# A change to a kernel

A Trainium2 kernel in raw Bass. Each change is traced through the code before it is run; then its result is given, and at the end why.

## The inputs

From the reference program:

~~~python
D_MODEL = 1024
BATCH = 1
SEQ = 256
DEPTH = 2
D_MIX = D_MODEL
D_ATTN = D_MIX // 2
D_CONV = D_MIX - D_ATTN
N_HEADS = 4
QK_NOPE = 128
QK_ROPE = 64
V_HEAD = D_ATTN // N_HEADS
Q_LORA = 256
KV_LORA = 128
CONV_WIDTH = 3
D_IN = Q_LORA + KV_LORA + QK_ROPE + 3 * D_CONV
ROPE_BASE = 10000.0
Q_BLOCK = 128
D_FF = 2816
N_EXPERTS = 8
TOP_K = 2
D_FF_EXPERT = 3584
N_DENSE = (DEPTH + 1) // 2
N_MOE = DEPTH // 2
RMS_EPS = 1e-6
LN_EPS = 1e-5
DEEPNORM_ALPHA = (2 * DEPTH) ** 0.25
DEEPNORM_BETA = (8 * DEPTH) ** -0.25
ADA_INIT_SCALE = 0.1
kernel_name = "hybrid_mla_shortconv_moe_deepnorm_adaln"
_drawn_inputs = setup_inputs
def setup_inputs(seed: int = 0) -> dict:
    key = jax.random.key(seed)
    ks = iter(jax.random.split(key, 32))
    nrm = lambda shape, std: jax.random.normal(next(ks), shape, jnp.float32) * std
    gain = lambda shape: 1.0 + nrm(shape, 0.01)
    L = DEPTH
    x = nrm((BATCH, SEQ, D_MODEL), 1.0)
    c = nrm((BATCH, D_MODEL), 1.0)
    positions = (jnp.arange(SEQ, dtype=jnp.int32)[None, :]
                 + jax.random.randint(next(ks), (BATCH, 1), 0, 1024, dtype=jnp.int32))
    b_ada = nrm((L, 6, D_MODEL), 0.01)
    b_ada = b_ada.at[:, 2].add(1.0).at[:, 5].add(1.0).reshape(L, 6 * D_MODEL)
    return {
        "x": x,
        "c": c,
        "positions": positions,
        "w_in": nrm((L, D_MODEL, D_IN), D_MODEL ** -0.5),
        "q_norm_g": gain((L, Q_LORA)),
        "kv_norm_g": gain((L, KV_LORA)),
        "w_uq": nrm((L, Q_LORA, N_HEADS * (QK_NOPE + QK_ROPE)), Q_LORA ** -0.5),
        "w_ukv": nrm((L, KV_LORA, N_HEADS * (QK_NOPE + V_HEAD)), KV_LORA ** -0.5),
        "conv_w": nrm((L, CONV_WIDTH, D_CONV), CONV_WIDTH ** -0.5),
        "mix_norm_g": gain((L, D_MIX)),
        "w_o": nrm((L, D_MIX, D_MODEL), D_MIX ** -0.5 * DEEPNORM_BETA),
        "w_ada": nrm((L, D_MODEL, 6 * D_MODEL), D_MODEL ** -0.5 * ADA_INIT_SCALE),
        "b_ada": b_ada,
        "ln1_g": gain((L, D_MODEL)),
        "ln1_b": nrm((L, D_MODEL), 0.01),
        "ln2_g": gain((L, D_MODEL)),
        "ln2_b": nrm((L, D_MODEL), 0.01),
        "ffn_w_gate": nrm((N_DENSE, D_MODEL, D_FF), D_MODEL ** -0.5),
        "ffn_w_up": nrm((N_DENSE, D_MODEL, D_FF), D_MODEL ** -0.5),
        "ffn_w_down": nrm((N_DENSE, D_FF, D_MODEL), D_FF ** -0.5 * DEEPNORM_BETA),
        "moe_router_w": nrm((N_MOE, D_MODEL, N_EXPERTS), D_MODEL ** -0.5),
        "moe_router_b": nrm((N_MOE, N_EXPERTS), 0.01),
        "moe_w_gate": nrm((N_MOE, N_EXPERTS, D_MODEL, D_FF_EXPERT), D_MODEL ** -0.5),
        "moe_w_up": nrm((N_MOE, N_EXPERTS, D_MODEL, D_FF_EXPERT), D_MODEL ** -0.5),
        "moe_w_down": nrm((N_MOE, N_EXPERTS, D_FF_EXPERT, D_MODEL), D_FF_EXPERT ** -0.5 * DEEPNORM_BETA),
    }
def setup_inputs(seed=0):
    import zlib
    import numpy as np
    out = dict(_drawn_inputs(seed))
    spreads = {}
    factors = {'q_norm_g': 6.894,
     'kv_norm_g': 8.0,
     'mix_norm_g': 8.0,
     'ln1_g': 2.713,
     'ln2_g': 3.415,
     'moe_router_b': 31.567,
     'ln2_b': 2.863}
    for name, (base, spread) in spreads.items():
        noise = np.random.default_rng([zlib.crc32(name.encode()), seed]).standard_normal(out[name].shape)
        drawn = base * np.exp(spread * noise) if base else spread * noise
        out[name] = __import__('jax').numpy.asarray(drawn.astype(out[name].dtype))
    for name, factor in factors.items():
        out[name] = (out[name] * factor).astype(out[name].dtype)
    return out
~~~

## The kernel

This version passes the check below. Parts that the changes do not touch are left out, as marked.

~~~python
from contextlib import ExitStack
import numpy as np
import concourse.bass as bass
from concourse import mybir
F32 = mybir.dt.float32
F32R = mybir.dt.float32r
I32 = mybir.dt.int32
ALU = mybir.AluOpType
ACT = mybir.ActivationFunctionType
AX_X = mybir.AxisListType.X
P = 128
D = 1024
KC = D // P
T = 256
TT = T // P
L = 2
# ... lines 17 to 20 left out
D_CONV = 512
CC = D_CONV // P
# ... lines 23 to 39 left out
UNIT = 1024
# ... lines 41 to 57 left out
BANK7 = [("ada", 0, 0, 0), "params", ("ada", 0, 1, 0)]
# ... lines 59 to 70 left out
MIX_FIRST, MIX_LATE = ((4, 5, 6, 7), (9,)), ((8, 9), (10, 11))
def split2pi():
    parts, rest = [], TWO_PI
    for bits in (8, 9, 9):
        scale = 2.0 ** (bits - 1 - np.floor(np.log2(abs(rest))))
        part = float(np.floor(rest * scale) / scale)
# ... lines 77 to 84 left out
def trunk(nc, a, out):
    with ExitStack() as ctx:
        def sb(name, shape, dt=F32, stack=ctx):
            return stack.enter_context(nc.sbuf_tensor(name, shape, dt))
        sems = {}
        def sem(name):
            sems[name] = ctx.enter_context(nc.semaphore(name))
            return sems[name]
        ps = ctx.enter_context(nc.psum_tensor("ps", [P, 8, 512], F32))
# ... lines 94 to 99 left out
        x_sb = sb("x_sb", [P, TT, D], stack=x_both)
        x_both.close()
        sb("x_first", [P, D])
        e_hi5 = sb("e_hi5", [P, D], F32R)
# ... lines 104 to 111 left out
        hx_hi0 = sb("hx_hi0", [P, KC // 2, T], F32R)
# ... lines 113 to 117 left out
        hx_lo0 = sb("hx_lo0", [P, KC // 2, T], F32R)
# ... lines 119 to 122 left out
        before = sb("before", [P, P])
# ... lines 124 to 197 left out
        late = ExitStack()
        qn_t = sb("qn_t", [P, HEADS, T], stack=late)
        kn_t = sb("kn_t", [P, HEADS, T], stack=late)
# ... lines 201 to 218 stand in the diff
        sb("half_pad", [P, HALF_PAD], stack=ff)
        w_hi = sb("w_hi", [P, SRING, UNIT], F32R, ff)
# ... lines 221 to 230 left out
        ff.close()
# ... lines 232 to 237 left out
        f_hi += [hx_lo0[:, :, :].rearrange("p c t -> p (c t)"), hx_hi1[:, :, :].rearrange("p c t -> p (c t)")]
        e_hi = [w_hi[:, k, :] for k in range(SRING)]
        e_hi += [hx_lo0[:, :, :].rearrange("p c t -> p (c t)"), e_hi5[:, :]]
# ... lines 241 to 251 left out
        bank7_full, bank7_free = sem("bank7_full"), sem("bank7_free")
# ... lines 253 to 266 left out
        score_mm, max_ready, exp_ready, prob_ready = (sem("score_mm"), sem("max_ready"), sem("exp_ready"),
                                                      sem("prob_ready"))
        pt_mm, pt_ready = sem("pt_mm"), sem("pt_ready")
# ... lines 270 to 275 stand in the diff
        hidt_mm, hid_hi_ready, hid_lo_ready = sem("hidt_mm"), sem("hid_hi_ready"), sem("hid_lo_ready")
        hid_hi_half, hid_lo_half = sem("hid_hi_half"), sem("hid_lo_half")
        logit_mm, rel_ready, expo_ready, chosen_ready = (sem("logit_mm"), sem("rel_ready"), sem("expo_ready"),
# ... lines 279 to 298 left out
        def load_ada(l, n):
            k = ADA_ORDER.index(("ada", l, n))
            src, parts = strip_src(l, n), 2 if k < EARLY else 1
            loads.append((("ada", l, n), [(q * SLOT // parts, (q + 1) * SLOT // parts, 4 // parts,
                                           src[:, q * 4 // parts:(q + 1) * 4 // parts, :]) for q in range(parts)],
                          (bank7_full, BANK7.index(("ada", l, n // 2, 0)) + 1) if k < EARLY else (ada_summed, k + 1)))
# ... lines 305 to 349 left out
        def slot_of(name):
            return raw[place_of[name]][:, :]
        def low_of(name):
            return low[place_of[name]][:, :]
        def wait_load(eng, name):
            eng.wait_ge(slot_full[place_of[name]], full_at[name])
# ... lines 356 to 382 left out
        def prm_col(l, name, k=0, n=1):
            base = PRM_AT[name] + l * dict(SMALL)[name] + k
            return prm[:, base:base + n]
        block = ctx.enter_context(nc.Block())
        @block.sync
        def _(sp):
# ... lines 389 to 432 left out
            for t in range(TT):
                for half in range(2):
                    cols = slice(half * 512, (half + 1) * 512)
                    sp.wait_ge(x_ready, TT * (2 * L - 1) + 2 * t + half + 1)
# ... lines 437 to 439 left out
        def _(pool):
# ... lines 441 to 460 left out
            count = [0]
            def link(ins):
# ... lines 463 to 468 stand in the diff
            link(pool.tensor_tensor(cnt[:, 1, E:], cnt[:, 2, E:], cnt[:, 2, E - 4:2 * E - 4], ALU.add))
            link(pool.tensor_tensor(rank[:, :], cnt[:, 1, E:], cnt[:, 0, E:], ALU.subtract))
            for r in range(OVER):
# ... lines 472 to 510 left out
        def _(act):
# ... lines 512 to 516 left out
            def ada_init(k):
# ... lines 518 to 523 left out
                else:
                    act.activation(ada_acc[:, k % 2, :], ada_bias[:, :], ACT.Copy, scale=ident[:, k:k + 1]).then_inc(ada_set, 1)
            def drain_ada(l, vec, part=0):
                use = bank7(("ada", l, vec, part))
                act.wait_ge(bank7_full, use + 1)
                if vec in GATES:
                    act.activation((gate1 if vec == 2 else gate2)[:, part * 512:(part + 1) * 512], ps[:, 7, :],
                                   ACT.Copy).then_inc(bank7_free, 1)
                elif (l, vec) in TURNED:
                    row = {0: 0, 1: 1, 3: 2}[vec]
                    for c in range(4):
                        block = ps[:, 7, c * P:(c + 1) * P]
                        e = act.activation(block, block, ACT.Copy, accum_out=modc[:, l, row, 4 * part + c:4 * part + c + 1])
                    e.then_inc(bank7_free, 1)
                else:
                    row = {0: 0, 1: 1, 3: 2, 4: 3}[vec]
                    one = vec in (1, 4)
                    act.activation(modc[:, l, row, :], ps[:, 7, 0:KC], ACT.Identity,
                                   bias=ones[:, 0:1] if one else eps[:, 2:3]).then_inc(bank7_free, 1)
                k = l * VECS + vec
                if part == ada_parts(l, vec) - 1 and k + 2 < L * VECS:
                    ada_init(k + 2)
            def modulate(v, l, row, last, t):
                if v == 0:
                    act.wait_ge(bank7_free, bank7(last) + 1)
                    shift, scale = modc[:, l, row, :], modc[:, l, row + 1, :]
                else:
                    act.wait_ge(fold_ready, v)
                    shift, scale = modf[:, v, 0, :], modf[:, v, 1, :]
                tok = slice(t * P, (t + 1) * P)
                for c in range(KC) if v >= 1 and t == 0 else ACT_C:
                    act.wait_ge(xt_mm, TT * KC * v + KC * t + (c | 3) + 1)
                    act.activation(h_t[:, c, tok], ps[:, XT_BANK[v][t] + c // 4, (c % 4) * P:(c % 4 + 1) * P], ACT.Identity,
                                   scale=scale[:, c:c + 1], bias=shift[:, c:c + 1]).then_inc(ht_ready, 1)
# ... lines 558 to 566 left out
            act.dma_start(ada_bias[0:L * VECS, :], a["b_ada"].rearrange("l (v n) -> (l v) n", n=D)).then_inc(bias_loaded, 16)
# ... lines 568 to 575 left out
            for name, rows in SMALL:
                src = a[name].rearrange("l j (k p) -> (l j k) p" if name == "conv_w" else "l (k p) -> (l k) p", p=P)
                act.dma_start(prm_rows[PRM_AT[name]:PRM_AT[name] + L * rows, :], src).then_inc(prm_loaded, 16)
# ... lines 579 to 581 left out
            drain_ada(0, 0)
            act.wait_ge(bank7_full, bank7("params") + 1)
            act.activation(prm[:, :], ps[:, 7, 0:PRM], ACT.Copy).then_inc(bank7_free, 1)
            drain_ada(0, 1)
            def mixer(l):
# ... lines 587 to 594 left out
                def unit(n):
# ... lines 596 to 600 left out
                    act.activation(w_mix[:, n % MRING, :], slot_of(name)[:, at:at + UNIT], ACT.Copy).then_inc(mix_hi, 1)
                def halve(b):
# ... lines 603 to 606 left out
                    act.activation(hx_hi[b][:, :, :], h_t[:, 4 * b:4 * b + 4, :], ACT.Copy).then_inc(hx_hi_ready, 1)
# ... lines 608 to 623 left out
                act.activation(rms[:, 1, :], ssq[:, 1, :], ACT.Sqrt, scale=1.0 / KV_LORA, bias=eps[:, 0:1]).then_inc(rms_ready, 1)
# ... lines 625 to 627 left out
                act.activation(gb_t[:, :, :].rearrange("p c t -> p (c t)"), ps[:, 0:2, :].rearrange("p b n -> p (b n)"),
                               ACT.Copy).then_inc(gb_ready, 1)
# ... lines 630 to 632 left out
                act.activation(gc_t[:, :, :].rearrange("p c t -> p (c t)"), ps[:, 2:4, :].rearrange("p b n -> p (b n)"),
                               ACT.Copy).then_inc(gc_ready, 1)
# ... lines 635 to 640 left out
                act.activation(kr_t[:, :, :].rearrange("p a t -> p (a t)"), ps[:, 6, :], ACT.Copy).then_inc(znt_ready, 1)
                unit(11)
                ln_rows(2 * l)
                if l == 0:
                    drain_ada(0, 2, 0)
                else:
                    drain_ada(1, 4)
                act.wait_ge(qn_mm, l + 1)
                act.activation(qn_t[:, :, :].rearrange("p c t -> p (c t)"), ps[:, 2:4, :].rearrange("p b n -> p (b n)"),
                               ACT.Copy).then_inc(qn_ready, 1)
                if l == 0:
                    drain_ada(0, 2, 1)
                act.wait_ge(kn_mm, l + 1)
                act.activation(kn_t[:, :, :].rearrange("p c t -> p (c t)"), ps[:, 4:6, :].rearrange("p b n -> p (b n)"),
                               ACT.Copy).then_inc(kn_ready, 1)
                act.wait_ge(v_mm, l + 1)
                act.activation(v_sb[:, :, :], ps[:, 0:2, :], ACT.Copy).then_inc(v_ready, 1)
                if l == 0:
                    drain_ada(0, 3)
                act.wait_ge(conv_ready, l + 1)
                act.activation(sq[:, :, :], cv[:, :, :], ACT.Square).then_inc(conv_sq, 1)
                for t in range(TT):
                    act.wait_ge(max_ready, TT * l + t + 1)
                    p = p0 if t == 0 else p1
                    for h in range(HEADS):
                        e = act.activation(p[:, h, :], p[:, h, :], ACT.Exp, scale=SCALE, bias=nmx[:, t, h:h + 1],
# ... lines 667 to 669 left out
                act.activation(gstd[:, 0, :], ps[:, 7, 0:TT], ACT.Sqrt, scale=1.0 / D_CONV,
                               bias=eps[:, 0:1]).then_inc(bank7_free, 1)
                def conv_rows(t, half, bank):
                    return act.activation(yv[:, t, half * 512:(half + 1) * 512], ps[:, bank, :], ACT.Copy,
                                          scale=grr[:, 0, t:t + 1])
# ... lines 675 to 677 left out
                act.wait_ge(yc_mm, 3 * l + 1)
                conv_rows(0, 0, 0)
                conv_rows(0, 1, 1).then_inc(yc_ready, 1)
                act.wait_ge(pt_mm, 3 * l + 1)
# ... lines 682 to 693 stand in the diff
                act.activation(gstd[:, 1, :], ps[:, 7, 0:TT], ACT.Sqrt, scale=1.0 / 512,
                               bias=eps[:, 0:1]).then_inc(bank7_free, 1)
# ... lines 696 to 705 stand in the diff
                    act.wait_ge(slot_full[moe_slot(m)], moe_full(i, m))
                act.wait_ge(unit_used, i * E_UNITS + (FF_UNITS + k - ERING + 1))
                act.activation(e_hi[k % ERING], raw[moe_slot(m)][:, (k % 4) * UNIT:(k % 4 + 1) * UNIT],
                               ACT.Copy).then_inc(unit_hi, 1)
# ... lines 710 to 717 left out
            def ff_hid(s):
# ... lines 719 to 721 left out
                act.activation(hid_hi[:, :].rearrange("p (f n) -> p f n", f=4), hid, ACT.Copy).then_inc(hid_hi_ready, 1)
            def ff_unit(name, lo, u):
# ... lines 724 to 727 left out
                act.activation(f_hi[u % ERING], slot_of(name)[:, lo:lo + UNIT], ACT.Copy).then_inc(unit_hi, 1)
            def drain_ff_ada(i):
                l, n = FF_ADA[i][1:]
                if n % 2:
                    for part in range(ada_parts(l, n // 2)):
                        drain_ada(l, n // 2, part)
# ... lines 734 to 738 left out
            act.activation(h_hi[:, 0:4, :], h_t[:, 0:4, :], ACT.Copy).then_inc(h_hi_ready, 1)
            act.wait_ge(ht2_ready, HT2[1] + 4)
            act.activation(h_hi[:, 4:8, :], h_t[:, 4:8, :], ACT.Copy).then_inc(h_hi_ready, 1)
            for k in range(4):
                ff_unit(("gu", 1), k * UNIT, k)
            for s in range(FF_STEPS + 1):
                u = ff_first_unit(s)
                if s < FF_STEPS:
                    for k in range(4):
                        if s >= 2:
                            ff_unit(("gu", s), k * UNIT, u + k)
# ... lines 750 to 754 left out
                if s >= 1:
                    for k in range(2):
                        ff_unit(("dn", s - 1), k * UNIT, u + k)
# ... lines 758 to 764 left out
            mixer(1)
            for k in range(2, 4):
# ... lines 767 to 776 stand in the diff
            act.wait_ge(rel_ready, 1)
            act.activation(expo[:, :, :], expo[:, :, :], ACT.Exp).then_inc(expo_ready, 1)
            def gathered(i):
                act.wait_ge(xg_mm, i + 4)
                for c in range(KC // 2):
                    e = act.activation(xg[:, c, :], ps[:, 5, c * P:(c + 1) * P], ACT.Identity,
                                       scale=modf[:, 3, 1, c:c + 1], bias=modf[:, 3, 0, c:c + 1])
                e.then_inc(xg_ready, 1)
                act.wait_ge(xg_ready, i + 2)
                act.activation(xg_hi[:, 0:KC // 2, :], xg[:, 0:KC // 2, :], ACT.Copy).then_inc(xg_hi_ready, 1)
            for n, (k, bank) in enumerate(((0, FIRST_BANKS[0]), (2, FIRST_BANKS[2]))):
                act.wait_ge(xg_mm, k + 1)
                for c in (2 * k, 2 * k + 1):
                    e = act.activation(xg[:, c, :], ps[:, bank, (c % 2) * P:(c % 2 + 1) * P], ACT.Identity,
                                       scale=modf[:, 3, 1, c:c + 1], bias=modf[:, 3, 0, c:c + 1])
                e.then_inc(xg_ready, 1)
                act.wait_ge(xg_ready, n + 1)
                act.activation(xg_hi[:, 2 * k:2 * k + 2, :], xg[:, 2 * k:2 * k + 2, :], ACT.Copy).then_inc(xg_hi_ready, 1)
            def turned(i, part):
                act.wait_ge(xg_mm, i + 4)
                for c in range(4 * part, 4 * part + 4):
                    e = act.activation(xg[:, c, :], ps[:, 5 + c // 4, (c % 4) * P:(c % 4 + 1) * P], ACT.Identity,
                                       scale=modf[:, 3, 1, c:c + 1], bias=modf[:, 3, 0, c:c + 1])
                if part == 1:
                    e.then_inc(xg_ready, 1)
            def turned_hi(i):
                act.wait_ge(xg_ready, i + 2)
                act.activation(xg_hi, xg, ACT.Copy).then_inc(xg_hi_ready, 1)
            def item(i, head, tail):
# ... lines 806 to 821 left out
                for k in range(HEAD if head else 0, E_UNITS + HEAD):
# ... lines 823 to 826 left out
                    for what, j in after.get(k, ()):
# ... lines 828 to 837 left out
                        elif what == "first_half":
                            act.wait_ge(hidt_mm, i * E_STEPS + (j + 1))
                            act.activation(hid_hi[:, 0:T], ps[:, 2, 0:T], ACT.Copy).then_inc(hid_hi_half, 1)
                        elif what == "second_half":
                            act.wait_ge(unit_used, i * E_UNITS + (FF_UNITS + E_UNITS - 4))
                            act.wait_ge(hid_lo_half, i + 1)
                            act.activation(hid_hi[:, T:], ps[:, 2, T:], ACT.Copy).then_inc(hid_hi_ready, 1)
                        elif what == "rows_out":
# ... lines 846 to 848 left out
                            for half in range(2):
                                if tail:
                                    act.activation(y_out[:, half * 512:(half + 1) * 512], ps[:, 3 + half, :],
                                                   ACT.Copy).then_inc(y_ready, 1)
                                else:
                                    act.wait_ge(gated_ready, (i - E + 1) * 2 + half + 1)
                                    act.activation(y_hi[half], y_gated[:, half * 512:(half + 1) * 512].rearrange(
                                        "p (f n) -> p f n", f=4), ACT.Copy).then_inc(y_ready, 1)
                        else:
                            act.wait_ge(hidt_mm, i * E_STEPS + (j + 1))
                            act.activation(hid_hi[:, :], ps[:, 2, :], ACT.Copy).then_inc(hid_hi_ready, 1)
# ... lines 860 to 873 left out
            act.activation(meanvar[:, 1, 0:1], meanvar[:, 1, 0:1], ACT.Copy, scale=-1.0 / D).then_inc(mean_ready, 1)
# ... lines 875 to 879 left out
            act.activation(std[:, 1:2], meanvar[:, 1, 1:2], ACT.Sqrt, scale=1.0 / D, bias=eps[:, 1:2]).then_inc(std_ready, 1)
        @block.vector
        def _(dve):
# ... lines 883 to 910 left out
            def ada(l, n):
                ada_part(l, n, 0, 4)
            def modulate(v, l, row, last, t):
                if v == 0:
                    dve.wait_ge(bank7_free, bank7(last) + 1)
                    shift, scale = modc[:, l, row, :], modc[:, l, row + 1, :]
                else:
                    shift, scale = modf[:, v, 0, :], modf[:, v, 1, :]
                tok = slice(t * P, (t + 1) * P)
                for c in DVE_C:
                    dve.wait_ge(xt_mm, TT * KC * v + KC * t + (c | 3) + 1)
                    dve.tensor_scalar(h_t[:, c, tok], ps[:, XT_BANK[v][t] + c // 4, (c % 4) * P:(c % 4 + 1) * P],
                                      scale[:, c:c + 1], shift[:, c:c + 1], ALU.mult, ALU.add).then_inc(ht2_ready, 1)
            def fold(v):
# ... lines 925 to 927 left out
                scale = modc[:, l, row + 1, :]
# ... lines 929 to 985 left out
            def mixer(l, behind):
# ... lines 987 to 989 left out
                def unit(n):
                    name, at, g = mix_weight(l, n)
                    dve.wait_ge(mix_hi, g + 1)
                    dve.tensor_tensor(low_of(name)[:, at:at + UNIT], slot_of(name)[:, at:at + UNIT],
                                      w_mix[:, n % MRING, :].bitcast(F32), ALU.subtract).then_inc(mix_lo, 1)
                def halve(b):
                    dve.wait_ge(hx_hi_ready, 2 * l + b + 1)
                    dve.tensor_tensor(hx_lo[b][:, :, :], h_t[:, 4 * b:4 * b + 4, :], hx_hi[b][:, :, :].bitcast(F32),
                                      ALU.subtract).then_inc(hx_lo_ready, 1)
# ... lines 999 to 1006 left out
                late = [(n, c) for n in MIX_LATE[l] for c in range(4)]
# ... lines 1008 to 1042 left out
                for c in range(CC):
                    dve.tensor_scalar(cv[:, c, :], cu[:, c, 2:], prm_col(l, "conv_w", 2 * CC + c), None, ALU.mult).then_inc(dve_order, 1)
# ... lines 1045 to 1053 left out
                for j in (1, 0):
                    dve.wait_ge(dve_order, count[0])
                    for c in range(CC):
                        dve.scalar_tensor_tensor(cv[:, c, :], cu[:, c, j:j + T], prm_col(l, "conv_w", j * CC + c),
                                                 cv[:, c, :], ALU.mult, ALU.add).then_inc(dve_order, 1)
# ... lines 1059 to 1063 left out
                dve.tensor_tensor(cv[:, :, :], cv[:, :, :], gb_t[:, :, :], ALU.mult).then_inc(conv_ready, 1)
                dve.wait_ge(conv_ready, l + 1)
                for c in range(CC):
                    ins = dve.tensor_scalar(cv_t[:, c, :], cv[:, c, :], prm_col(l, "mix_norm_g", 4 + c), None, ALU.mult)
# ... lines 1068 to 1074 left out
                sums(late, 1)
                dve.wait_ge(score_mm, TT * l + 2)
                s1 = ps[:, 4:6, :].rearrange("p b (h s) -> p (b h) s", h=2)
                dve.tensor_copy(p1[:, :, 0:P], s1[:, :, 0:P])
                link(dve.tensor_tensor(p1[:, :, P:T], s1[:, :, P:T], mask, ALU.add))
                link(dve.tensor_reduce(mx[:, 1, :], p1[:, :, :], AX_X, ALU.max))
                dve.tensor_scalar(nmx[:, 1, :], mx[:, 1, :], -SCALE, None, ALU.mult).then_inc(max_ready, 1)
                for t in range(TT):
                    dve.wait_ge(exp_ready, TT * l + t + 1)
                    link(dve.reciprocal(rden[:, t, :], den[:, t, :]))
                    p = p0 if t == 0 else p1
# ... lines 1086 to 1088 left out
                    if t == 0:
                        sums(late, 1)
                dve.wait_ge(bank7_free, bank7(("ssq_conv", l)) + 1)
                dve.reciprocal(grr[:, 0, :], gstd[:, 0, :]).then_inc(grr_ready, 1)
                sums(late, 1)
# ... lines 1094 to 1097 left out
                    link(dve.tensor_tensor(yv[:, t, :], yv[:, t, :], gate1[:, :], ALU.mult))
                    link(dve.scalar_tensor_tensor(yv[:, t, :], x_sb[:, t, :], ALPHA, yv[:, t, :], ALU.mult, ALU.add))
                if l >= 1:
# ... lines 1101 to 1112 stand in the diff
                conv_part(1)
                dve.wait_ge(bank7_free, bank7(("ssq_attn", l)) + 1)
                link(dve.reciprocal(grr[:, 1, :], gstd[:, 1, :]))
                def gated(t, half, cols):
                    if t == 0 and half == 1:
                        behind(1)
                    dve.wait_ge(ya_mm, 2 * TT * l + 2 * t + half + 1)
# ... lines 1120 to 1131 left out
            def ff_unit(name, lo, u):
                dve.wait_ge(unit_hi, u + 1)
                dve.tensor_tensor(low_of(name)[:, lo:lo + UNIT], slot_of(name)[:, lo:lo + UNIT],
                                  f_hi[u % ERING].bitcast(F32), ALU.subtract).then_inc(unit_lo, 1)
# ... lines 1136 to 1139 left out
            def hidden_lo(n, value):
                dve.wait_ge(hid_hi_ready, n + 1)
                dve.tensor_tensor(hid_lo[:, :].rearrange("p (f n) -> p f n", f=4), value,
                                  hid_hi[:, :].bitcast(F32).rearrange("p (f n) -> p f n", f=4),
                                  ALU.subtract).then_inc(hid_lo_ready, 1)
            dve.wait_ge(x_loaded, 16 * TT)
            mixer(0, lambda t: None)
            for half in range(2):
                c0 = slice(4 * half, 4 * half + 4)
                dve.wait_ge(h_hi_ready, half + 1)
                dve.tensor_tensor(h_lo[:, c0, :], h_t[:, c0, :], h_hi[:, c0, :].bitcast(F32),
                                  ALU.subtract).then_inc(h_lo_ready, 1)
# ... lines 1152 to 1174 left out
            dve.wait_ge(bank7_free, bank7(("ada", 0, 5, 1)) + 1)
# ... lines 1176 to 1189 left out
            def moe_lo(i, k):
                m = k // 4
                dve.wait_ge(unit_hi, i * E_UNITS + (FF_UNITS + k + 1))
                part = slice((k % 4) * UNIT, (k % 4 + 1) * UNIT)
                dve.tensor_tensor(low[moe_slot(m)][:, part], raw[moe_slot(m)][:, part],
                                  e_hi[k % ERING].bitcast(F32), ALU.subtract).then_inc(unit_lo, 1)
# ... lines 1196 to 1199 left out
            for ap in (pads[:], cnt[:]):
                dve.memset(ap, 0.0)
# ... lines 1202 to 1208 stand in the diff
            for t in range(TT):
                ins = dve.max(top[:, t, :], logit[:, t, :])
# ... lines 1211 to 1228 left out
            for t in range(TT):
                ins = dve.tensor_scalar(expo[:, t, :], logit[:, t, :], top[:, t, 0:1], None, ALU.subtract)
# ... lines 1231 to 1253 left out
            for n, (k, bank) in enumerate(((1, FIRST_BANKS[1]), (3, FIRST_BANKS[3]))):
# ... lines 1255 to 1264 left out
                dve.tensor_tensor(xg_lo[:, other, :], xg[:, other, :], xg_hi[:, other, :].bitcast(F32),
                                  ALU.subtract).then_inc(xg_lo_ready, 1)
                dve.wait_ge(xg2_hi, n + 1)
                dve.tensor_tensor(xg_lo[:, pair, :], xg[:, pair, :], xg_hi[:, pair, :].bitcast(F32),
                                  ALU.subtract).then_inc(xg_lo_ready, 1)
            def gathered(i):
# ... lines 1271 to 1282 left out
                dve.tensor_tensor(xg_lo[:, half, :], xg[:, half, :], xg_hi[:, half, :].bitcast(F32),
                                  ALU.subtract).then_inc(xg_lo_ready, 4)
# ... lines 1285 to 1288 left out
            def item(i, head, tail):
# ... lines 1290 to 1305 left out
                for k in range(HEAD if head else 0, E_UNITS + HEAD):
# ... lines 1307 to 1310 left out
                    for what, j in after.get(k, ()):
# ... lines 1312 to 1318 left out
                        elif what == "turned_lo":
                            dve.wait_ge(xg_hi_ready, i + 3)
                            dve.tensor_tensor(xg_lo, xg, xg_hi.bitcast(F32), ALU.subtract).then_inc(xg_lo_ready, 4)
                        elif what == "first_half":
                            dve.wait_ge(hid_hi_half, i + 1)
                            dve.tensor_tensor(hid_lo[:, 0:T], ps[:, 2, 0:T], hid_hi[:, 0:T].bitcast(F32),
                                              ALU.subtract).then_inc(hid_lo_half, 1)
                        elif what == "second_half":
                            dve.wait_ge(hid_hi_ready, i * E_STEPS + (FF_STEPS + j + 1))
                            dve.tensor_tensor(hid_lo[:, T:], ps[:, 2, T:], hid_hi[:, T:].bitcast(F32),
                                              ALU.subtract).then_inc(hid_lo_ready, 1)
# ... lines 1330 to 1346 left out
                def gated_lo(half):
                    dve.wait_ge(y_ready, i * 2 + (half + 1))
                    dve.tensor_tensor(y_lo[half], y_gated[:, half * 512:(half + 1) * 512].rearrange("p (f n) -> p f n", f=4),
                                      y_hi[half].bitcast(F32), ALU.subtract).then_inc(y_lo_ready, 1)
# ... lines 1351 to 1369 left out
            def code_rows(part):
# ... lines 1371 to 1378 left out
                elif part == 1:
                    dve.tensor_reduce(code_max[:, :], y_code[:, :, :], AX_X, ALU.max)
                    link(dve.tensor_reduce(code_sum[:, :], y_code[:, :, :], AX_X, ALU.add))
                    dve.tensor_tensor(code_sum[:, :], code_sum[:, :], code_max[:, :], ALU.subtract)
# ... lines 1383 to 1387 left out
                else:
                    dve.tensor_reduce(y_share[:, 0, :], y_part[:, :, :], AX_X, ALU.add)
                    link(dve.tensor_reduce(y_share[:, 1, :], in_first[:, :, :], AX_X, ALU.add))
                    dve.tensor_tensor(y_share[:, 1, :], y_share[:, 1, :], y_share[:, 0, :], ALU.subtract)
# ... lines 1392 to 1395 left out
            def add_rows(t, part):
# ... lines 1397 to 1403 left out
                    m = dve.scalar_tensor_tensor(y_first[t], y_second[t], y_share[:, 1, t:t + 1], y_first[t], ALU.mult, ALU.add)
                elif part == 2:
                    m = dve.tensor_tensor(y_first[t], y_first[t], gate2[:, :], ALU.mult)
# ... lines 1407 to 1412 stand in the diff
                item(i, True, True)
            dve.wait_ge(plan_ready, 1)
            n_items = dve.value_load(plan_i[0:1, 0:1], min_val=E, max_val=ITEMS)
            dve.wait_ge(bank7_free, len(BANK7))
# ... lines 1417 to 1422 left out
            def finish():
# ... lines 1424 to 1430 left out
                dve.wait_ge(ln_loaded, 32 * 2 * L)
                for t in range(TT):
                    if t == 0:
                        dve.wait_ge(var_ready, TT * (2 * L - 1) + 1)
                    else:
                        dve.wait_ge(mean_ready, 1)
                    dve.scalar_tensor_tensor(yv[:, t, :], x_res[:, t, :], meanvar[:, t, 0:1], ln_g[:, :],
                                             (ALU.subtract, ALU.add)[t], ALU.mult).then_inc(z_ready, 1)
                    dve.wait_ge(std_ready, TT * (2 * L - 1) + t + 1)
# ... lines 1440 to 1453 left out
        def _(pe):
            def use_bank7(use):
                k = bank7(use)
                if k >= 1:
                    pe.wait_ge(bank7_free, k)
            def ada(l, vec, part=0):
                k = l * VECS + vec
                use_bank7(("ada", l, vec, part))
                acc = ada_acc[:, k % 2, :]
                if 2 * k < EARLY:
                    pe.wait_ge(c_ready, 1)
                    rows = [n for n in (2 * vec, 2 * vec + 1) if n in PE_ROWS]
                    for n in rows:
                        wait_load(pe, ("ada", l, n))
                        w = slot_of(("ada", l, n))[:, 3 * D:4 * D]
                        for c in range(KC):
                            pe.matmul(ps[:, 7, c:c + 1], w[:, c * P:(c + 1) * P], c_act[:, 4 * (n % 2) + 3:4 * (n % 2) + 4],
                                      start=(n == rows[0] and c == 0), stop=False, skip_group_check=True)
                    pe.wait_ge(ada_summed, 2 * (k + 1))
                    for c in range(KC):
                        m = pe.matmul(ps[:, 7, c:c + 1], acc[:, c * P:(c + 1) * P], ones[:, 0:1],
                                      start=False, stop=True, skip_group_check=True)
                    m.then_inc(bank7_full, 1)
                    return
                pe.wait_ge(ada_summed, 2 * (k + 1))
                if (l, vec) in TURNED:
                    for c in range(4):
                        at = (4 * part + c) * P
                        m = pe.transpose(ps[:, 7, c * P:(c + 1) * P], acc[:, at:at + P], ident[:, :])
                elif vec in GATES:
                    m = pe.matmul(ps[:, 7, :], ones[:, :], acc[:, part * 512:(part + 1) * 512], start=True, stop=True)
                else:
                    for c in range(KC):
                        m = pe.matmul(ps[:, 7, c:c + 1], acc[:, c * P:(c + 1) * P], ones[:, 0:1], start=True, stop=True)
                m.then_inc(bank7_full, 1)
            def warm(n, bank, l):
                pe.wait_ge(bank7_free, bank7(("ada", l, 2, 0)) + 1)
                for _ in range(n):
                    pe.matmul(ps[:, bank, :], ident[:, :], gate1[:, 0:512], start=True, stop=True)
# ... lines 1493 to 1516 left out
            def three(o, x_hi, x_lo, hi, lo, first, last):
                pe.matmul(o, x_lo, hi, start=first, stop=False, skip_group_check=True)
                pe.matmul(o, x_hi, lo, start=False, stop=False, skip_group_check=True)
                return pe.matmul(o, x_hi, hi, start=False, stop=last, skip_group_check=True)
            def mixer(l):
# ... lines 1522 to 1611 left out
                pe.wait_ge(conv_sq, l + 1)
# ... lines 1613 to 1621 left out
                oc = slot_of(("oc", l)).rearrange("p (c n) -> p c n", c=4)
                def conv_rows(t, half, bank):
                    for c in range(CC):
                        m = pe.matmul(ps[:, bank, :], cv_t[:, c, t * P:(t + 1) * P], oc[:, c, half * 512:(half + 1) * 512],
                                      start=(c == 0), stop=(c == CC - 1))
                    return m
                conv_rows(0, 0, 0)
                conv_rows(0, 1, 1).then_inc(yc_mm, 1)
                for t, bank, s in ((0, 2, 0), (1, 4, 0), (1, 5, 1)):
                    pe.wait_ge(prob_ready, TT * l + t + 1)
                    for h in range(HEADS):
                        m = pe.transpose(ps[:, bank, h * P:(h + 1) * P], (p0, p1)[t][:, h, s * P:(s + 1) * P], ident[:, :])
                    m.then_inc(pt_mm, 1)
                conv_rows(1, 0, 3).then_inc(yc_mm, 1)
# ... lines 1636 to 1643 left out
                conv_rows(1, 1, 6).then_inc(yc_mm, 1)
                pe.wait_ge(attn_sq, 2 * (l + 1))
                use_bank7(("ssq_attn", l))
                for t in range(TT):
                    for c in range(HEADS):
# ... lines 1649 to 1659 stand in the diff
                            pe.wait_ge(yc_ready, 3 * l + 2)
# ... lines 1661 to 1674 stand in the diff
                for f in range(2):
                    for c in range(KC):
                        pe.wait_ge(*chunk_ready(1, t, c))
# ... lines 1678 to 1680 left out
            def ff_rows(s, what, bank):
                for k in range(2):
# ... lines 1683 to 1685 left out
                    at = (2 * what + k) * UNIT
                    lo = low_of(("gu", s))[:, at:at + UNIT].rearrange("p (c n) -> p c n", c=4)
                    for f in range(2):
                        for c in range(4):
                            cc, cols = 4 * k + c, slice(f * P, (f + 1) * P)
                            m = three(ps[:, bank, f * T:(f + 1) * T], hi[:, c, cols], lo[:, c, cols],
# ... lines 1692 to 1694 left out
            def ff_down(s):
                pe.wait_ge(hid_lo_ready, s + 1)
                last = s == FF_STEPS - 1
                def part(f, t, half):
                    u = (FF_UNITS - 2 if last else ff_first_unit(s + 1) + 4) + f
                    pe.wait_ge(unit_lo, u + 1)
                    x = slice(f * T + t * P, f * T + (t + 1) * P)
                    cols = slice(half * 512, (half + 1) * 512)
# ... lines 1703 to 1747 left out
            mixer(1)
            pe.wait_ge(rt_loaded, 32)
# ... lines 1750 to 1756 stand in the diff
                    pe.matmul(o, h_t[:, c, t * P:(t + 1) * P], router_w[:, c, :], start=(c == 0), stop=False)
                m = pe.matmul(o, ones[0:1, :], router_b[:, :], start=False, stop=True)
            m.then_inc(logit_mm, 1)
            warm(3, 1, 1)
# ... lines 1761 to 1766 left out
            warm(1, 1, 1)
# ... lines 1768 to 1784 left out
            pe.wait_ge(bank7_free, len(BANK7))
# ... lines 1786 to 1908 left out
~~~

## The check

Each version is built for the chip and then run in the instruction-level simulator with its race detector on. The run must end, and the outputs must be finite and agree with the reference within bounds. A version can fail by a data race, a semaphore race, a deadlock, NaN or inf, wrong values, a read of memory that it has not written, or a refusal by the build. The simulator fills memory that was never written with NaN and refuses most reads of bytes that still belong to an earlier tile. The race detector takes semaphore waits and drains, with what follows from them, as order. Queue order serves between TensorE's matmuls and transposes, except in the row-tile case below; on another engine it does not order a compute instruction's write after an earlier compute instruction's read, whatever the distance. It also counts as data races, when nothing orders them, two engines on one PSUM bank and 32-partition quadrant, reads included; two matmuls from different row tiles of one tiling mode into one bank and quadrant; and two Pool instructions in which different Q7 cores both read or both write the same 16 partitions, the cores being counted from each operand's start partition. A wait on an engine's compute instruction covers its earlier compute instructions. Most reads of SBUF or PSUM bytes last written under another tensor's name are refused, padding included.

## Change 1, to the kernel above

~~~diff
--- before.py
+++ after.py
@@ -201,18 +201,25 @@
         v_sb = sb("v_sb", [P, TT, HEADS * VH], stack=late)
         late.close()
         w_mix = sb("w_mix", [P, MRING, UNIT], F32R, mix)
+        a_lo = sb("a_lo", [P, CC, T], F32R, late)
+        late.close()
         gb_t = sb("gb_t", [P, CC, T], stack=mix)
+        oa_hi3 = sb("oa_hi3", [P, UNIT], F32R, late)
+        late.close()
         gc_t = sb("gc_t", [P, CC, T], stack=mix)
         cv = sb("cv", [P, CC, T], stack=late)
         late.close()
         hx_lo1 = sb("hx_lo1", [P, KC // 2, T], F32R, mix)
+        oa_hi2 = sb("oa_hi2", [P, UNIT], F32R, late)
+        late.close()
         cu = sb("cu", [P, CC, T + 2], stack=mix)
         mix.close()
         hx_hi, hx_lo = (hx_hi0, hx_hi1), (hx_lo0, hx_lo1)
         rp_k = cu[:, 0, 2:].rearrange("p (k t r) -> p k t r", k=4, t=TT)
         rp_q = h_t[:, 4:8, :].rearrange("p k (t h r) -> p k t h r", t=TT, h=HEADS)
         p0 = zn[:, :, :].rearrange("p t n -> p (t n)")[:, 0:HEADS * P].rearrange("p (h s) -> p h s", h=HEADS)
-        p1, cv_t, a_t = gb_t, gc_t, cv
+        p1, cv_t, a_hi = gb_t, gc_t, hx_lo1
+        oa_hi = (hx_hi0[:, :, :].rearrange("p c t -> p (c t)"), hx_lo0[:, :, :].rearrange("p c t -> p (c t)"), oa_hi2[:, :], oa_hi3[:, :])
         p_t0, p_t1 = qn_t, kn_t[:, :, 0:P]
         sq = h_t[:, 0:CC, :]
         ff = ExitStack()
@@ -270,6 +277,7 @@
         conv_ready, conv_sq, conv_scaled = sem("conv_ready"), sem("conv_sq"), sem("conv_scaled")
         gstd_ready, grr_ready = sem("gstd_ready"), sem("grr_ready")
         yc_mm, yc_ready = sem("yc_mm"), sem("yc_ready")
+        oa_rounded, oa_low, a_hi_ready = sem("oa_rounded"), sem("oa_low"), sem("a_hi_ready")
         attn_mm, attn_sq, attn_scaled, ya_mm = sem("attn_mm"), sem("attn_sq"), sem("attn_scaled"), sem("ya_mm")
         var_ready, std_ready = sem("var_ready"), sem("std_ready")
         silu_done, hid_done = sem("silu_done"), sem("hid_done")
@@ -463,6 +471,12 @@
                 count[0] += 1
                 ins.then_inc(pool_order, 1)
                 pool.wait_ge(pool_order, count[0])
+            for l in range(L):
+                for c in range(4):
+                    part = slice(c * UNIT, (c + 1) * UNIT)
+                    pool.wait_ge(oa_rounded, 4 * l + c + 1)
+                    pool.tensor_tensor(low_of(("oa", l))[:, part], slot_of(("oa", l))[:, part], oa_hi[c].bitcast(F32),
+                                       ALU.subtract).then_inc(oa_low, 1)
             pool.wait_ge(routed, 1)
             link(pool.tensor_tensor(cnt[:, 1, E:], cnt[:, 0, E:], cnt[:, 0, E - 1:2 * E - 1], ALU.add))
             link(pool.tensor_tensor(cnt[:, 2, E:], cnt[:, 1, E:], cnt[:, 1, E - 2:2 * E - 2], ALU.add))
@@ -682,12 +696,24 @@
                 act.activation(p_t0[:, :, 0:P], ps[:, 2, :].rearrange("p (h q) -> p h q", h=HEADS), ACT.Copy).then_inc(pt_ready, 1)
                 act.wait_ge(pt_mm, 3 * l + 3)
                 act.activation(p_t1[:, :, :], ps[:, 5, :].rearrange("p (h q) -> p h q", h=HEADS), ACT.Copy).then_inc(pt_ready, 1)
+                def out_unit(c):
+                    act.activation(oa_hi[c], slot_of(("oa", l))[:, c * UNIT:(c + 1) * UNIT], ACT.Copy).then_inc(oa_rounded, 1)
+                wait_load(act, ("oa", l))
+                out_unit(0)
+                out_unit(1)
                 act.wait_ge(yc_mm, 3 * l + 2)
                 conv_rows(1, 0, 3).then_inc(yc_ready, 1)
                 for b in range(2):
                     act.wait_ge(attn_mm, 2 * l + b + 1)
                     act.activation(sq[:, 2 * b:2 * b + 2, :], ps[:, b, :].rearrange("p (h q) -> p h q", h=2),
                                    ACT.Square).then_inc(attn_sq, 1)
+                    for h in (2 * b, 2 * b + 1):
+                        e = act.activation(a_hi[:, h, :], ps[:, b, (h % 2) * T:(h % 2 + 1) * T], ACT.Copy,
+                                           scale=prm_col(l, "mix_norm_g", h))
+                    e.then_inc(a_hi_ready, 1)
+                out_unit(2)
+                act.wait_ge(yc_mm, 3 * l + 3)
+                out_unit(3)
                 act.wait_ge(yc_mm, 3 * l + 3)
                 conv_rows(1, 1, 6).then_inc(yc_ready, 1)
                 act.wait_ge(bank7_full, bank7(("ssq_attn", l)) + 1)
@@ -696,10 +722,8 @@
                 if l == 0:
                     drain_ada(0, 4)
                 else:
-                    drain_ada(1, 5, 0)
                     moe_hi(0, 0)
                     moe_hi(0, 1)
-                    drain_ada(1, 5, 1)
             def moe_hi(i, k):
                 m = k // 4
                 if k % 4 == 0:
@@ -767,10 +791,13 @@
                 moe_hi(0, k)
             layer_std(2, 0)
             modulate(3, 1, 2, None, 0)
+            act.wait_ge(ya_mm, 2 * TT * L)
             moe_hi(0, 4)
             layer_std(2, 1)
+            drain_ada(1, 5, 0)
             moe_hi(0, 5)
             modulate(3, 1, 2, None, 1)
+            drain_ada(1, 5, 1)
             for t in range(TT):
                 act.wait_ge(xn_ready, TT * 2 + t + 1)
                 act.dma_start(xn_rows[t * P:(t + 1) * P, :], yv[:, t, :]).then_inc(rows_stored, 16)
@@ -1101,12 +1128,11 @@
                     dve.wait_ge(x_ready, TT * 2 * l)
                 dve.wait_ge(bank7_free, bank7(("ada", l, 2, 1)) + 1)
                 sums(late, 2)
-                dve.wait_ge(conv_sq, l + 1)
                 for h in range(HEADS):
                     if h % 2 == 0:
-                        dve.wait_ge(attn_sq, 2 * l + h // 2 + 1)
-                    ins = dve.tensor_scalar(a_t[:, h, :], ps[:, h // 2, (h % 2) * T:(h % 2 + 1) * T],
-                                            prm_col(l, "mix_norm_g", h), None, ALU.mult)
+                        dve.wait_ge(a_hi_ready, 2 * l + h // 2 + 1)
+                    ins = dve.scalar_tensor_tensor(a_lo[:, h, :], ps[:, h // 2, (h % 2) * T:(h % 2 + 1) * T],
+                                                   prm_col(l, "mix_norm_g", h), a_hi[:, h, :].bitcast(F32), ALU.mult, ALU.subtract)
                 ins.then_inc(attn_scaled, 1)
                 sums(late, len(late))
                 conv_part(0)
@@ -1202,7 +1228,6 @@
             dve.memset(place[:, :, ITEMS:], -1.0)
             dve.memset(share[:, :, ITEMS:], 0.0)
             dve.tensor_copy(e_no[:, :], slot_no[:, 0:E])
-            dve.wait_ge(bank7_free, len(BANK7))
             moe_lo(0, 4)
             dve.wait_ge(logit_mm, 1)
             link(dve.tensor_copy(logit[:, :, :], ps[:, 0, 0:TT * E].rearrange("p (t e) -> p t e", t=TT)))
@@ -1407,6 +1432,7 @@
                 else:
                     m = dve.tensor_tensor(x_res[:, t, :], x_res[:, t, :], y_first[t], ALU.add)
                 m.then_inc(y_added, 1)
+            dve.wait_ge(bank7_free, len(BANK7))
             residual(2, 0)
             residual(2, 1)
             with dve.Fori(0, E - 1) as i:
@@ -1649,11 +1675,8 @@
                         m = pe.matmul(ps[:, 7, t:t + 1], sq[:, c, t * P:(t + 1) * P], ones[:, 0:1],
                                       start=(c == 0), stop=(c == HEADS - 1))
                 m.then_inc(bank7_full, 1)
-                if l == 1:
-                    ada(1, 5, 0)
                 pe.wait_ge(attn_scaled, l + 1)
-                wait_load(pe, ("oa", l))
-                oa = slot_of(("oa", l)).rearrange("p (c n) -> p c n", c=4)
+                oa_lo = low_of(("oa", l))
                 for t in range(TT):
                     for half in range(2):
                         if t == 1 and half == 1:
@@ -1661,14 +1684,15 @@
                         for c in range(4):
                             if t == 1 and half == 1 and c == 2:
                                 turn_input(2 * l + 1, 0)
-                            m = pe.matmul(ps[:, (4, 2)[t] + half, :], a_t[:, c, t * P:(t + 1) * P],
-                                          oa[:, c, half * 512:(half + 1) * 512], start=(c == 0), stop=(c == 3))
+                            if t == 0 and half == 0:
+                                pe.wait_ge(oa_low, 4 * l + c + 1)
+                            tok = slice(t * P, (t + 1) * P)
+                            m = three(ps[:, (4, 2)[t] + half, :], a_hi[:, c, tok], a_lo[:, c, tok],
+                                      oa_hi[c][:, half * 512:(half + 1) * 512],
+                                      oa_lo[:, c * UNIT + half * 512:c * UNIT + (half + 1) * 512], c == 0, c == 3)
                         m.then_inc(ya_mm, 1)
-                        if t == 0 and half == 0:
-                            if l == 0:
-                                ada(0, 4)
-                            else:
-                                ada(1, 5, 1)
+                        if t == 0 and half == 0 and l == 0:
+                            ada(0, 4)
             mixer(0)
             def ff_first(t, what):
                 w = slot_of(("gu", 0))[:, what * 2048:(what + 1) * 2048].rearrange("p (c n) -> p c n", c=KC)
@@ -1750,7 +1774,9 @@
             for t in range(TT):
                 o = ps[:, 0, t * E:(t + 1) * E]
                 if t == 1:
-                    warm(3, 1, 1)
+                    ada(1, 5, 0)
+                    warm(1, 1, 1)
+                    ada(1, 5, 1)
                     turn_input(3, 1)
                 for c in range(KC):
                     pe.wait_ge(*chunk_ready(3, t, c))
~~~

### Trace

1. The hunks, in order.
- Allocation: `a_lo` is laid under `gb_t`, `oa_hi3` under `gc_t`, `oa_hi2` under `cu`. `a_hi` is `hx_lo1`. `oa_hi` is `hx_hi0`, `hx_lo0`, `oa_hi2`, `oa_hi3`.
- Semaphores `oa_rounded`, `oa_low`, `a_hi_ready` are new.
- Pool: eight subtractions into `low_of(("oa", l))`.
- ACT mixer: four `out_unit` calls, four scaled copies into `a_hi`; both drains of ada(1,5) leave.
- ACT after `mixer(1)`: a `ya_mm` wait, and the two drains.
- DVE: `a_lo` replaces `a_t`; the `conv_sq` wait goes; the last `bank7_free` wait moves to before `residual(2, 0)`.
- PE: `three` for the output projection into banks 4, 5, 2, 3; ada(1,5) moves into the router loop.

2. Sizes. `a_lo` is 4*256*4 = 4096 bytes, as is `gb_t`. `oa_hi3` is 1024*4 = 4096, as is `gc_t`. `oa_hi2` is 4096 and `cu` is 4*258*4 = 4128. Each temporary is closed before the mix tensor is placed, so the stack top does not rise.

3. Is `a_hi` written while `cv`, which shares its bytes, is still being read? ACT squares `cv` and increments `conv_sq`; PE waits for it and produces the bank 7 sum, for which ACT waits. The DVE reads of `cv` feed `cv_t`, consumed by `conv_rows` on PE before `attn_mm`. ACT writes `a_hi` only after `act.wait_ge(attn_mm, 2 * l + b + 1)`. Dropping the DVE `conv_sq` wait loses nothing, since DVE no longer writes those bytes.

4. Banks 0 and 1. For b=0 ACT squares bank 0, copies heads 0 and 1, and increments `a_hi_ready` to 2l+1. DVE waits at h=0 for 2l+1 and at h=2 for 2l+2. ACT and DVE therefore never read one bank together. The DVE instruction takes one PSUM tensor and one SBUF tensor, which respects the Trainium skill's PSUM limit of one tensor input for VectorE.

5. `a_lo` over `p1` (`gb_t`). PE transposes of `p1` raise `pt_mm`, ACT answers with `pt_ready`, the attention products follow, then `a_hi_ready`, then the DVE write. The chain covers the PE reads and the earlier DVE and ACT uses. PE reads `a_lo` after `attn_scaled`, incremented at h=3.

6. `oa_hi` units. Units 0 and 1 follow `pt_mm` 3l+3, later on PE than the input projections that read `hx_hi0` and `hx_lo0`. Unit 3 overlays `cv_t`; `act.wait_ge(yc_mm, 3 * l + 3)` stands before it and covers the last convolution product. Unit 2 overlays `cu` and comes after both `attn_mm` waits; ACT already passed `conv_ready`, and the scratch `rp_k` belongs to work before the scores.

7. Does layer 1 read padding of `cu` left under the name `oa_hi2`? The tap j=0 reads `cu[:, c, 0:T]`, so columns 0 and 1 count, and `oa_hi2` covers all four pairs. The lines that set them are left out. The `ff` stack is opened after `mix.close()`, so it reuses mix space between the two mixers, which makes a refill per layer likely; the printed lines do not settle it.

8. Pool counts. For l=0 the waits are 1..4 and for l=1 they are 5..8; ACT increments four times per layer, in unit order. Each subtraction raises `oa_low`; PE waits 4l+c+1 in the first pass, and later passes need no more. Start partitions are 0 for all operands, so each Q7 core keeps to its own 16 partitions, and consecutive units touch disjoint columns. No operand is in PSUM. The low slot's former readers lie before the slot's reload, whose wait is left out.

9. `three` sums `a_lo*oa_hi`, `a_hi*oa_lo`, `a_hi*oa_hi`; `start` falls on c=0 and `stop` on c=3. One group fills one 512-column bank. The slices `c * UNIT + half * 512` match the old (c n) layout with n = 1024. The values gain only rounding at the low-times-low term.

10. Deadlock in the projection? ACT `out_unit(3)` needs `yc_mm` 3l+3, issued by PE ahead of the square sum; PE does not need `oa_low` until after that. The new early `wait_load(act, ("oa", l))` stands before `a_hi_ready`, while DVE runs `sums(late, len(late))` after it. If the oa load waited on those sums, a cycle would form; the loader's order is left out, and nothing printed ties them.

11. Bank 7 after the move. PE order is the attention sum, ada(1,5,0), ada(1,5,1), as before. At router t=1, PE fills part 0 and then waits for its drain. ACT drains it after `layer_std(2, 1)`, whose rows depend on finished `ya_mm`. PE fills part 1 and issues `turn_input(3, 1)`; ACT's `modulate(3, 1, 2, None, 1)` consumes that before draining part 1. `turn_input` does not follow the part 1 drain, so there is no cycle. k=11 has no `ada_init(k + 2)`.

12. The moved DVE wait protects `gate2`, read in `add_rows` part 2. It now precedes `residual(2, 0)`; another full wait stands after `plan_ready`. `moe_lo(0, 4)` has its own `unit_hi` wait and the logits copy waits for `logit_mm`.

13. The early expert units. `moe_hi(0, 0)` to `moe_hi(0, 3)` write `w_hi` slots, which lie in the `ff` stack over mix space, with no printed wait for the projection. Could they strike `a_lo`, `oa_hi2` or `oa_hi3` while PE reads them? The old kernel held `cv` live at the same point, so `w_hi[0..3]` cannot cover `hx_lo1`. The late tensors `qn_t`, `kn_t`, `v_sb` take 12288 bytes under `w_mix`, so `w_mix` has at least three units. With four units, no pad and no earlier mix tensor, `w_hi` would coincide with `w_mix` and miss everything new; with three it would reach `gb_t`. `MRING` and `HALF_PAD` are left out.

14. The ring unit after `w_hi` is `hx_lo0`, which is `oa_hi[1]`. If `SRING` is 4, as the name `e_hi5` suggests, that is `moe_hi(0, 4)`. The new `act.wait_ge(ya_mm, 2 * TT * L)` is 8, the final count of four per layer over two layers, so that reuse is ordered.

15. Weighing. The riskiest visible reuse is `hx_lo0`, closed by the wait for 8. All printed handshakes count out and no cycle appears. The doubts are the byte positions of `w_hi`, a race if wrong, then the `cu` padding and the loader order. None is shown to fail, so the forecast is a pass with the race as the leading alternative.

Verdict before the run: it passes the check (chance of passing: 64 in 100).

### Result

The version passed the check. It also gave the right result on a Trainium2 chip.

## Why change 1 passed

A near version read memory that it had not written, or went out of bounds:

~~~text
RuntimeError: Attempt to read data for sbuf tensor x_sb (id: 21) accessed memory that's potentially conflicting with
  - e_hi5 (line 88, 
~~~

From that version to this one:

~~~diff
--- before.py
+++ after.py
@@ -205,9 +205,11 @@
         late.close()
         gb_t = sb("gb_t", [P, CC, T], stack=mix)
+        oa_hi3 = sb("oa_hi3", [P, UNIT], F32R, late)
+        late.close()
         gc_t = sb("gc_t", [P, CC, T], stack=mix)
         cv = sb("cv", [P, CC, T], stack=late)
         late.close()
         hx_lo1 = sb("hx_lo1", [P, KC // 2, T], F32R, mix)
-        oa_hi3 = sb("oa_hi3", [P, UNIT], F32R, late)
+        oa_hi2 = sb("oa_hi2", [P, UNIT], F32R, late)
         late.close()
         cu = sb("cu", [P, CC, T + 2], stack=mix)
@@ -218,5 +220,5 @@
         p0 = zn[:, :, :].rearrange("p t n -> p (t n)")[:, 0:HEADS * P].rearrange("p (h s) -> p h s", h=HEADS)
         p1, cv_t, a_hi = gb_t, gc_t, hx_lo1
-        oa_hi = (hx_hi0[:, :, :].rearrange("p c t -> p (c t)"), hx_lo0[:, :, :].rearrange("p c t -> p (c t)"), e_hi5[:, :], oa_hi3[:, :])
+        oa_hi = (hx_hi0[:, :, :].rearrange("p c t -> p (c t)"), hx_lo0[:, :, :].rearrange("p c t -> p (c t)"), oa_hi2[:, :], oa_hi3[:, :])
         p_t0, p_t1 = qn_t, kn_t[:, :, 0:P]
         sq = h_t[:, 0:CC, :]
@@ -711,4 +713,5 @@
                     e.then_inc(a_hi_ready, 1)
                 out_unit(2)
+                act.wait_ge(yc_mm, 3 * l + 3)
                 out_unit(3)
                 act.wait_ge(yc_mm, 3 * l + 3)
~~~

The place that could most easily have broken is where the four rounded units of the output weight are kept. Units 0 and 1 reuse `hx_hi0` and `hx_lo0`; units 2 and 3 get `oa_hi2` and `oa_hi3`, laid under `cu` and `gc_t`.

The near version put unit 2 in `e_hi5`. That name is allocated after `x_both.close()`, beside `sb("x_first", [P, D])`, so it shares bytes with `x_sb`. `x_sb` is still live in the mixer: `dve.scalar_tensor_tensor(yv[:, t, :], x_sb[:, t, :], ALPHA, ...)` reads it. ACT's write of `e_hi5` made those bytes another tensor's, and the message names exactly that pair, a read of `x_sb` against `e_hi5`. The rule, stated by the check, is that most reads of bytes last written under another tensor's name are refused.

The passing line is `oa_hi2 = sb("oa_hi2", [P, UNIT], F32R, late)`. Its bytes belong to `cu`, whose convolution reads precede `attn_mm`, which ACT awaits before `out_unit(2)`. `oa_hi3` then lies on `cv_t`, still read by `conv_rows(1, 1, 6)`; the added `act.wait_ge(yc_mm, 3 * l + 3)` before `out_unit(3)` orders that write. What happens without that wait was not run.

The trace in hindsight. The forecast was right. Steps 2 and 6 decided it: the temporaries fit under mix tensors, and units 2 and 3 wait for `attn_mm` and `yc_mm`. The trace did not name `x_sb` or `e_hi5` as the rejected home.

Step 10 holds in "PE does not need `oa_low` until after that": PE issues `conv_rows(1, 1, 6)` ahead of the square sum, and its first `oa_low` wait stands in the projection after it, so no cycle results there. 

Step 7 guessed at the writes of `cu` columns 0 and 1, step 10 at the loader's order, step 13 at `MRING` and `HALF_PAD`, step 14 at `SRING`. The pass closes these as far as the check sees. Recounted: 2 * TT * L = 8 and 4 * l + c + 1 = 5..8 for l = 1.

To carry over. When a change borrows another tensor's bytes for a temporary, list every name on those bytes and find each one's last read, as with `x_sb` under `e_hi5`; then find the wait that puts the new write after that read.
